# A change to a kernel

A Trainium2 kernel in raw Bass. Each change is traced through the code before it is run; then its result is given, and at the end why.

## The inputs

From the reference program:

~~~python
D_MODEL = 1024
BATCH = 1
SEQ = 128
DEPTH = 4
DEC_BATCH = 1
DEC_SEQ = 256
PAST_LEN = 128
GRID_W = 64
N_MIXERS = 3
N_A = (DEPTH + 2) // 3
N_B = (DEPTH + 1) // 3
N_C = DEPTH // 3
N_MOD = 9
D_FF = ((8 * D_MODEL // 3 + 127) // 128) * 128
EPS = 1e-6
H_A = D_MODEL // 128
DK_A = 128
DV_A = 128
INNER_A = H_A * DV_A
CONV_K = 5
CHUNK = 64
H_B = D_MODEL // 128
DH_B = 64
Q_BLOCK = 128
ROPE_BASE = 10000.0
POOL_WINDOWS = (2, 4, 8, 16)
POOL_GW = D_MODEL // 4
kernel_name = 'hybrid_diffusion_prefix_trunk_step'
F32 = jnp.float32
_drawn_inputs = setup_inputs
def setup_inputs(seed: int = 0) -> dict:
    key = jax.random.key(seed)
    ks = iter(jax.random.split(key, 40))
    D = D_MODEL
    def nrm(shape, s=1.0):
        return jax.random.normal(next(ks), shape, F32) * s
    inp = {}
    inp['x_prompt'] = nrm((BATCH, SEQ, D))
    inp['x_sample'] = nrm((DEC_BATCH, DEC_SEQ, D))
    inp['state_a'] = nrm((DEC_BATCH, N_A, 2, H_A, DK_A, DV_A), 0.1)
    inp['cache_k'] = nrm((DEC_BATCH, N_B, PAST_LEN, H_B, 2 * DH_B))
    inp['cache_v'] = nrm((DEC_BATCH, N_B, PAST_LEN, H_B, 2 * DH_B))
    inp['c'] = nrm((DEC_BATCH, D))
    inp['c_ctx'] = nrm((D,))
    inp['w_mod'] = nrm((DEPTH, D, N_MOD * D), 0.5 * D ** -0.5)
    inp['b_mod'] = nrm((DEPTH, N_MOD * D), 0.01)
    inp['norm_g'] = 1.0 + nrm((DEPTH, 3, D), 0.02)
    inp['ffn_wg'] = nrm((DEPTH, 2, D, D_FF), D ** -0.5)
    inp['ffn_wu'] = nrm((DEPTH, 2, D, D_FF), D ** -0.5)
    inp['ffn_wd'] = nrm((DEPTH, 2, D_FF, D), D_FF ** -0.5)
    inp['a_w_in'] = nrm((N_A, D, 4 * INNER_A + 4 * H_A), D ** -0.5)
    inp['a_conv'] = nrm((N_A, CONV_K, 3 * INNER_A), CONV_K ** -0.5)
    a_val = jax.random.uniform(next(ks), (N_A, 2, H_A), F32, minval=1.0, maxval=16.0)
    inp['a_A_log'] = jnp.log(a_val)
    dt = jnp.exp(jax.random.uniform(next(ks), (N_A, 2, H_A), F32,
                                    minval=math.log(1e-3), maxval=math.log(1e-1)))
    inp['a_dt_bias'] = dt + jnp.log(-jnp.expm1(-dt))
    inp['a_norm_g'] = 1.0 + nrm((N_A, DV_A), 0.02)
    inp['a_w_out'] = nrm((N_A, INNER_A, D), INNER_A ** -0.5)
    inp['b_w_qkv'] = nrm((N_B, D, 3 * H_B * 2 * DH_B), D ** -0.5)
    inp['b_lam'] = nrm((N_B, 4, DH_B), 0.1)
    inp['b_norm_g'] = 1.0 + nrm((N_B, 2 * DH_B), 0.02)
    inp['b_w_out'] = nrm((N_B, H_B * 2 * DH_B, D), (H_B * 2 * DH_B) ** -0.5)
    inp['c_w_pool'] = nrm((N_C, 4, POOL_GW, POOL_GW), POOL_GW ** -0.5)
    inp['c_scale'] = 1.0 + nrm((N_C, D), 0.02)
    inp['final_g'] = 1.0 + nrm((D,), 0.02)
    return inp
def setup_inputs(seed=0):
    import zlib
    import numpy as np
    out = dict(_drawn_inputs(seed))
    spreads = {}
    factors = {'a_norm_g': 8.0, 'b_norm_g': 92.78, 'c_scale': 138.377, 'final_g': 21.105}
    for name, (base, spread) in spreads.items():
        noise = np.random.default_rng([zlib.crc32(name.encode()), seed]).standard_normal(out[name].shape)
        drawn = base * np.exp(spread * noise) if base else spread * noise
        out[name] = __import__('jax').numpy.asarray(drawn.astype(out[name].dtype))
    for name, factor in factors.items():
        out[name] = (out[name] * factor).astype(out[name].dtype)
    return out
~~~

## The kernel

This version passes the check below. Parts that the changes do not touch are left out, as marked.

~~~python
import math
import numpy as np
import concourse.bass as bass
from concourse import mybir
from concourse.alu_op_type import AluOpType as ALU
F32 = mybir.dt.float32
F32R = mybir.dt.float32r
BF16 = mybir.dt.bfloat16
ACT = mybir.ActivationFunctionType
AX = mybir.AxisListType
P = 128
D = 1024
# ... lines 13 to 25 left out
DH = 64
CHANNEL_SPANS = ((0, TP), (TP, T))
PART = KT * P
# ... lines 29 to 35 stand in the diff
AB = 4 * HEADS
MOD_TILES = 2
MOD_UNITS = N_MOD * KT // MOD_TILES
MOD_PROLOGUE = 3 * KT // MOD_TILES
MOD_PER_FFN = 18
MOD_ON_PE = (1, 3, 5, 7, 9)
# ... lines 42 to 94 left out
def build(nc, inp, out, stages=3 * DEPTH):
# ... lines 96 to 149 left out
    def place(name, shape, dtype=F32, at=None):
        size = int(np.prod(shape[1:])) * 4
        if at is None:
            at = top[0]
            top[0] += size + (-size) % 32
        assert at + size <= nc.sbuf_usable_end, (name, at + size, nc.sbuf_usable_end)
        return nc.alloc_sbuf_tensor_at(name, shape, dtype, offset=at)
    region_raw = top[0]
    raw = place("raw", [P, 2, 3, PART])
    region_m = top[0]
# ... lines 160 to 166 left out
    ident = place("ident", [P, P])
# ... lines 168 to 189 left out
    KB = 1024
# ... lines 191 to 197 left out
    silu_g = place("silu_g", [P, 2, T], at=region_r + 36 * KB)
    hidden = place("hidden", [P, 2, T], at=region_r + 39 * KB)
    hid_hi = place("hid_hi", [P, 2, T], F32R, at=region_r + 42 * KB)
    hid_lo = place("hid_lo", [P, 2, T], F32R, at=region_r + 45 * KB)
    final_row = place("final_row", [P, D], at=region_r)
# ... lines 203 to 212 stand in the diff
    blocks = place("blocks", [P, 32, MAPS], at=region_m)
    gcT = place("gcT", [P, 3, P], F32R, at=region_m + 11 * KB)
    halves = place("halves", [P, 3, 2, 64], F32R, at=region_m + 13 * KB)
    two_hot = place("two_hot", [P, MAPS], F32R, at=region_m + 10 * KB + 768)
    qkvz = place("qkvz", [P, 4 * HEADS, T], at=region_r)
    dn_o = place("dn_o", [P, NT, HEADS, P], at=region_r + 24 * KB)
    dn_k = place("dn_k", [P, NT, HEADS, P], at=region_a)
    dn_v = place("dn_v", [P, NT, HEADS, P], at=region_a + 12 * KB)
    state = place("state", [P, 2, HEADS, P], at=region_w)
    att = place("att", [P, MAPS, P], at=region_w + 8 * KB)
# ... lines 223 to 229 stand in the diff
    sub_prod = place("sub_prod", [P, 900], at=region_w + 36 * KB + 4 * 33 * BLK * 4)
    sq_tmp = place("sq_tmp", [P, NT, HEADS, P], at=region_r + 12 * KB)
    at_q = place("at_q", [P, NT, D], at=region_r)
    at_k = place("at_k", [P, NT, D], at=region_r + 12 * KB)
    at_v = place("at_v", [P, NT, D], at=region_r + 24 * KB)
# ... lines 235 to 250 left out
    banks = nc.alloc_psum_tensor("bank", [P, 8, 512], F32)
    ps = [banks[:, i] for i in range(8)]
# ... lines 253 to 298 left out
    bb_set, cc_ready, mask_copied, gathered = (sem(n) for n in ("bb_set", "cc_ready", "mask_copied", "gathered"))
    c0_sq, c0_scaled, o_sq, o_sum, o_root, o_scaled = (sem(n) for n in ("c0_sq", "c0_scaled", "o_sq", "o_sum", "o_root", "o_scaled"))
    w_mm, w_dve, w_act, w_pool = ([sem(f"w_{e}{j}") for j in range(4)] for e in ("mm", "dve", "act", "pool"))
# ... lines 302 to 342 left out
    class Steps:
        def __init__(self, eng, s):
            self.eng, self.s, self.n = eng, s, 0
        def settle(self, ins):
            self.n += 1
            ins.then_inc(self.s, 1)
            self.eng.wait_ge(self.s, self.n)
    CHUNK_OF = ((0, 0), (1, 2), (2, 1))
# ... lines 351 to 354 left out
    def map_at(w, d, quad):
        return 24 * quad + 8 * w + 4 * d
# ... lines 357 to 370 stand in the diff
               ("y4 z4 y5 t4 z5 y6 t5 z6 ks qs vn oi",) * 2),
        "dve": (("c y4 c4 y5 c5 y6 c6 vs o", "c y4 c4 y5 c5 y6 c6 vs"),
                ("y4 c4 y5 c5 y6 c6 r vs st o",) * 2,
                ("y4 c4 y5 c5 y6 c6 r o",) * 2),
        "act": (("b4 b5 vn st",) * 2, ("b4 b5 qs vn",) * 2, ("b4 b5 qs vn",) * 2),
        "pool": (("be vb nc nb",) * 2, ("vb gl nc nb",) * 2, ("vb add",) * 2)}
    def event(engine, j, a, w, name):
        waves = [EVENTS[engine][i][j // 2].split() for i in range(WAVES)]
        return sum(map(len, waves)) * a + sum(map(len, waves[:w])) + waves[w].index(name) + 1
    SM_X, SM_G, SM_GC, SM_TOTAL, SM_EG, SM_GLAST, SM_EKD, SM_NBEG, SM_BETA, SM_B, SM_ABS, SM_NSP = range(12)
    SM_GB, SM_NEG = SM_X, SM_ABS
    def small(which, c, d, quad):
# ... lines 383 to 397 stand in the diff
    block = nc.Block()
    block.__enter__()
    @block.sync
    def _(sp):
        def load_unit(unit):
# ... lines 403 to 412 left out
            if ph.name == "ffn":
                src = inp["ffn_w"][ph.index, bass.ds(unit.local, 1)].rearrange("u p c -> (u p) c")
            elif ph.name == "a_in":
                src = inp["a_in_w"][ph.index // 3, bass.ds(unit.local, 1)].rearrange("u p c -> (u p) c")[:, 0:width]
            elif ph.name == "b_in":
                src = inp["b_in_w"][bass.ds(unit.local, 1)].rearrange("u p c -> (u p) c")
            elif ph.name == "a_out":
                src = inp["a_out_w"][ph.index // 3, :, unit.k * 3 * PART:unit.k * 3 * PART + width]
            elif ph.name == "b_out":
                src = inp["b_out_w"][:, unit.k * 3 * PART:unit.k * 3 * PART + width]
            else:
                src = inp["c_w"]
            sp.dma_start(dst, src).then_inc(raw_landed[unit.slot], 16)
        def load_mod(m, slot, layer, unit):
            sp.wait_ge(*mod_count(m - 1))
            src = inp["mod_w"][layer, bass.ds(unit, 1)].rearrange("u p c -> (u p) c")
            sp.dma_start(mod_raw[:, slot].rearrange("p t c -> p (t c)"), src).then_inc(mod_landed[slot], 16)
        sp.dma_start(cond[:].rearrange("p c k -> p (c k)"), inp["cond"].to_broadcast([P, 2 * D])).then_inc(cond_in, 16)
        sp.dma_start(cond_cols, inp["cond_cols"]).then_inc(cond_in, 16)
        for m in range(MOD_PROLOGUE):
            dst, landed, _ = mod_operand(m)
            src = inp["mod_rows"][MOD_ON_PE.index(m)] if m in MOD_ON_PE else inp["mod_w"][0, m]
            sp.dma_start(dst.rearrange("p t c -> p (t c)"), src).then_inc(landed, 16)
            if m >= MOD_PROLOGUE - 2:
                load_unit(Unit(phases[0], m - MOD_PROLOGUE + 2))
        for stage in range(NORMS):
            for ph in by_stage[stage]:
                if ph.name == "ffn":
                    f = ph.index
                    def load_body(b, first, last):
                        if f == 1 and first:
                            for d in range(2):
                                for quad in range(2):
                                    sp.wait_ge(w_dve[2 * d + quad], event("dve", 2 * d + quad, 0, 2, "o"))
# ... lines 447 to 463 left out
                elif ph.name == "a_out":
                    a = ph.index // 3
                    for quad in range(2):
                        hs = heads_of(quad)
                        for d in range(2):
                            j = 2 * d + quad
                            sp.wait_ge(w_act[j], event("act", j, a, 0, "st"))
# ... lines 471 to 474 left out
                    for j in range(4):
                        sp.wait_ge(w_mm[j], event("mm", j, a, 2, "vn"))
# ... lines 477 to 495 left out
    def _(pool):
        steps = Steps(pool, pool_seq)
        pool.dma_start(cols[:], inp["cols"]).then_inc(consts_in, 16)
        pool.dma_start(ident[:], inp["ident"]).then_inc(consts_in, 16)
        for t in range(NT):
            src = inp["x_prompt"] if t == 0 else inp["x_sample"][(t - 1) * P:t * P]
            pool.dma_start(x[:, t], src).then_inc(x_in, 16)
        pool.dma_start(tri[:], inp["tri"]).then_inc(consts_in, 16)
        pool.dma_start(rope_tab[:], inp["rope_tab"]).then_inc(consts_in, 16)
        pool.dma_start(rows[:], inp["rows"].to_broadcast([P, ROWS])).then_inc(consts_in, 16)
# ... lines 506 to 515 left out
        def residual(r):
            for t in range(NT - 1):
                for half in range(2):
                    span = slice(512 * half, 512 * half + 512)
                    pool.wait_ge(res_prod, 6 * r + 2 * t + half + 1)
# ... lines 521 to 536 left out
        def delta_net(layer):
# ... lines 538 to 541 left out
            pool.dma_start(dn_const[:], inp["dn_const"]).then_inc(mask_in, 16)
# ... lines 543 to 546 left out
            pool.memset(bb[:].rearrange("p g i c -> p g (i c)")[:, :, 0:BLK * BLK:BLK + 1], 1.0).then_inc(bb_set, 1)
            pool.wait_ge(bb_set, a + 1)
            for e, (c, quad) in enumerate(MAP_ORDER[:4]):
                for d in range(2):
# ... lines 551 to 555 left out
                    for b in range(4):
                        rows_of = slice(32 * b, 32 * b + 32)
                        ins = pool.tensor_copy(blocks[rows_of, :, i:i + GROUP].rearrange("p f m -> p m f"),
                                               amap[rows_of, i:i + GROUP, 32 * b:32 * b + 32])
                        if b < 3:
                            steps.settle(ins)
                    ins.then_inc(gathered, 1)
            pool.wait_ge(gathered, 8 * a + 8)
            def mm(j, w, name):
# ... lines 565 to 571 stand in the diff
                    i = map_at(wave_of(c, d), d, quad)
                    pool.wait_ge(decay_exp, N_DECAY * a + 2 * (N_MAP + e) + d + 1)
                    pool.tensor_tensor(att[:, i:i + GROUP], att[:, i:i + GROUP], kq_copy[e][:], ALU.mult).then_inc(att_done, 1)
            def scaled_values(j, w, dst):
                d, quad = divmod(j, 2)
# ... lines 577 to 588 stand in the diff
            spread_next(0)
            for w in range(1, WAVES):
                for j in range(4):
                    mm(j % 2, 0, "oi") if w == 1 else mm(j, w - 1, "oi")
                    scaled_values(j, w, W_O[w][j])
                if w == 2:
                    for j in range(4):
                        pool.wait_ge(w_dve[j], event("dve", j, a, 1, "o"))
# ... lines 597 to 602 left out
                for j in range(4):
                    d, quad = divmod(j, 2)
                    hs = heads_of(quad)
                    if w == 1:
                        mm(j, 1, "qs")
                        pool.tensor_tensor(state[:, d, hs], state[:, d, hs], small(SM_GLAST, CHUNK_OF[1][d], d, quad),
                                           ALU.mult).then_inc(w_pool[j], 1)
                    else:
                        other = 2 * (1 - d) + quad
                        pool.wait_ge(w_act[j], event("act", j, a, 2, "qs"))
                        pool.wait_ge(w_dve[other], event("dve", other, a, 1, "o"))
                        pool.tensor_tensor(W_O[2][j], W_O[2][j], dn_o[:, CHUNK_OF[2][d], heads_of(quad)], ALU.add).then_inc(w_pool[j], 1)
# ... lines 615 to 621 left out
        for r in range(NORMS):
# ... lines 623 to 633 left out
            if r == NORMS - 1:
                pool.wait_ge(gate_mm, 4 * NORMS)
                pool.dma_start(final_row[:], inp["final_g"].to_broadcast([P, D])).then_inc(final_in, 16)
# ... lines 637 to 642 left out
    def _(act):
        steps = Steps(act, act_seq)
        def round_part(unit, q):
# ... lines 646 to 653 left out
            act.activation(split_hi[:, unit.slot, q, 0:w], raw[:, unit.slot, q, 0:w], ACT.Copy).then_inc(hi_ready, 1)
# ... lines 655 to 670 left out
        def gate_rows(r, rows=range(4), banks=range(4)):
            for i, bank in zip(rows, banks):
                act.wait_ge(gate_mm, 4 * r + i + 1)
                act.activation(gate_bc[:, i // 2, (i % 2) * 512:(i % 2) * 512 + 512], ps[bank][:], ACT.Copy).then_inc(gate_ready, 1)
# ... lines 675 to 714 left out
        def ffn(ph, r):
            f = ph.index
            s0 = FT * f
            def body(b, first, last):
                for u in range(2):
# ... lines 720 to 739 left out
                    act.activation(hid_hi[:, par], hidden[:, par], ACT.Copy).then_inc(hid_hi_done, 1)
# ... lines 741 to 747 left out
        def proj_a(ph):
            a = ph.index // 3
            def copy_padded(i, w, unit, q):
# ... lines 751 to 763 left out
                act.activation(scratch[:, 2 + w % 2, 0:CONV_OUT], scratch[:, w % 2, 0:CONV_OUT], ACT.Copy, scale=weight).then_inc(first_tap, 1)
# ... lines 765 to 788 left out
            for k in range(8, ph.units):
                unit = Unit(ph, k)
                nxt = Unit(ph, k + 1) if k + 1 < ph.units else None
                for q in range(3):
# ... lines 793 to 798 left out
                    act.activation(qkvz[:, i], ps[PROJ_BANK[i % 3]][:, 0:T], ACT.Copy).then_inc(tile_used, 1)
# ... lines 800 to 806 left out
            def turned_values(heads):
                for h in heads:
                    act.wait_ge(tokT_done, 16 * a + h + 1)
                    act.activation(dn_v[:, :, h], ps[2 + h % 2][:, 0:T].rearrange("p (c e) -> p c e", c=NT), ACT.Copy).then_inc(tok_v, 1)
# ... lines 811 to 820 left out
            act.activation(gcT[:], ps[5][:, 0:T].rearrange("p (i c) -> p i c", i=3), ACT.Copy).then_inc(gcT_copied, 1)
# ... lines 822 to 824 left out
            act.activation(flat(SM_EKD), flat(SM_EKD), ACT.Exp).then_inc(decay_out, 1)
        def delta_net(layer):
# ... lines 827 to 840 left out
            for e, (c, quad) in enumerate(MAP_ORDER):
                act.wait_ge(kq_mm, N_MAP * a + e + 1)
                act.activation(kq_copy[e][:].rearrange("p h c -> p (h c)"), ps[6 + e % 2][:], ACT.Copy).then_inc(kq_copied, 1)
# ... lines 844 to 846 left out
            for h in range(HEADS):
                act.wait_ge(tokT_done, 16 * a + HEADS + h + 1)
                act.activation(dn_k[:, :, h], ps[2 + h % 4][:, 0:T].rearrange("p (c e) -> p c e", c=NT), ACT.Copy).then_inc(tok_k, 1)
            act.activation(qkvz[:, 24:32].rearrange("p h t -> p (h t)"), qkvz[:, 24:32].rearrange("p h t -> p (h t)"),
                           ACT.Silu).then_inc(z_ready, 1)
# ... lines 852 to 861 stand in the diff
                    act.wait_ge(w_dve[j], event("dve", j, a, w, "r"))
                    for h in range(GROUP):
                        at = GROUP * quad + h
                        ins = act.activation(W_O[w][j][:, h], ps[4 + j][:, P * h:P * h + P], ACT.Copy,
                                             scale=dn_small[:, SM_EG, CHUNK_OF[w][d], d, at:at + 1])
                    ins.then_inc(w_act[j], 1)
                for j in range(4):
                    mm(j, "vn")
                    act.activation(W_Y[j][:].rearrange("p h c -> p (h c)"), ps[j if w else 4 + j][:], ACT.Copy).then_inc(w_act[j], 1)
                for j in range(0 if w else 4):
                    d, quad = divmod(j, 2)
                    mm(j, "ds")
                    act.activation(state[:, d, heads_of(quad)].rearrange("p h c -> p (h c)"), ps[4 + j][:], ACT.Copy).then_inc(w_act[j], 1)
            for j in OUT_ORDER:
                d, quad = divmod(j, 2)
                act.wait_ge(w_dve[j], event("dve", j, a, 2, "o"))
                t = CHUNK_OF[2][d]
                act.activation(sq_tmp[:, t, heads_of(quad)], dn_o[:, t, heads_of(quad)], ACT.Square).then_inc(o_sq, 1)
        def tail(layer, kind, out_ph):
# ... lines 881 to 883 left out
            for h in range(HEADS):
# ... lines 885 to 887 left out
                else:
# ... lines 889 to 891 left out
                    act.activation(row, ps[6 + h % 2][:, 0:T], ACT.Copy, scale=at_small[:, AT_NORM:AT_NORM + 1]).then_inc(on_ready, 1)
                    act.wait_ge(on_ready, HEADS * layer + h + 1)
                act.activation(xT_hi[:, h], row, ACT.Copy).then_inc(ohi_ready, 1)
# ... lines 895 to 899 left out
        def attention(ph, out_ph):
# ... lines 901 to 917 left out
            for h in range(HEADS):
                act.wait_ge(head_tr, 2 * h + 1)
                act.activation(qT[:, h], ps[h % 2][:, 0:T], ACT.Copy, scale=DH ** -0.5).then_inc(q_head, 1)
# ... lines 921 to 925 left out
            for i in range(items + 2):
# ... lines 927 to 936 left out
                if i >= 2:
# ... lines 938 to 942 left out
                    act.activation(probT[:, par, 0:keys], ps[4 * par + 2][:, 0:keys], ACT.Copy).then_inc(pT_copied, 1)
# ... lines 944 to 993 left out
    def _(dve):
        steps = Steps(dve, dve_seq)
# ... lines 996 to 1120 left out
        def residual(r, last_unit):
            dve.wait_ge(gate_ready, 4 * r + 4)
            for i in range(2 * NT):
                t, half = divmod(i, 2)
# ... lines 1125 to 1135 left out
        def proj_a(ph):
            a = ph.index // 3
            def convolve(i, w):
                dve.wait_ge(first_tap, 24 * a + i + 1)
                for tap in range(1, CONV):
                    weight = cols[:, bass.ds(COL_CONV + 24 * CONV * a + CONV * i + tap, 1)]
                    for part, (lo, hi) in enumerate(CONV_PARTS):
                        src, dst = scratch[:, w % 2, lo + tap:hi + tap], scratch[:, 2 + w % 2, lo:hi]
                        if tap > 1:
                            dve.wait_ge(conv_step, CONV_STEPS * (24 * a + i) + len(CONV_PARTS) * (tap - 2) + part + 1)
                        dve.scalar_tensor_tensor(dst, src, weight, dst, ALU.mult, ALU.add).then_inc(conv_step, 1)
# ... lines 1147 to 1202 left out
            dve.tensor_tensor(two_hot[:], ident[:, 0:MAPS], ident[:, 64:64 + MAPS], ALU.add).then_inc(two_hot_ready, 1)
# ... lines 1204 to 1214 left out
            dve.tensor_tensor(flat(SM_EKD), flat(SM_TOTAL), flat(SM_GC), ALU.subtract).then_inc(decay_in, 1)
            dve.wait_ge(decay_out, a + 1)
            dve.scalar_tensor_tensor(flat(SM_NBEG), flat(SM_BETA), -1.0, flat(SM_EG), ALU.mult, ALU.mult).then_inc(small_ready, 1)
        def delta_net(layer):
            a = layer // 3
            def bank(i):
                return ps[i][:].rearrange("p (h c) -> p h c", h=GROUP)
# ... lines 1222 to 1224 left out
            for e, (c, quad) in enumerate(MAP_ORDER):
                dve.wait_ge(kk_mm, N_MAP * a + e + 1)
                for d in range(2):
# ... lines 1228 to 1230 left out
                    if e >= 4:
                        for b in range(4):
                            rows_of, of_block = slice(32 * b, 32 * b + 32), slice(32 * b, 32 * b + 32)
                            dve.tensor_tensor(blocks[rows_of, :, i:i + GROUP].rearrange("p f m -> p m f"), bank(e % 2)[rows_of, :, of_block],
                                              decay_ring[n % 3][rows_of, :, of_block], ALU.mult)
                    dve.tensor_tensor(amap[:, i:i + GROUP], bank(e % 2), decay_ring[n % 3][:], ALU.mult).then_inc(amap_done, 1)
# ... lines 1237 to 1249 left out
            for part in range(2):
                b4 = bb[:, 2 * part:2 * part + 2]
                dve.transpose(cc[:, part], b4.rearrange("p h i c -> p i h c"))
                ins = dve.transpose(bc[:, part], b4.rearrange("p h i c -> p c h i"))
            ins.then_inc(cc_ready, 1)
# ... lines 1255 to 1261 stand in the diff
                at = HEADS * t + GROUP * quad
                dve.wait_ge(o_sq, 4 * a + n + 1)
                dve.tensor_reduce(sumsq[:, at:at + GROUP], sq_tmp[:, t, heads_of(quad)], AX.X, ALU.add).then_inc(o_sum, 1)
            def normalised(n):
                d, quad = divmod(OUT_ORDER[n], 2)
                t, heads = CHUNK_OF[2][d], heads_of(quad)
                dve.wait_ge(o_root, 5 * a + n + 2)
                r = rstd[:, HEADS * t + heads.start:HEADS * t + heads.stop].rearrange("p (h o) -> p h o", o=1).to_broadcast([P, GROUP, P])
                dve.tensor_tensor(dn_o[:, t, heads], dn_o[:, t, heads], r, ALU.mult).then_inc(o_scaled, 1)
# ... lines 1271 to 1290 stand in the diff
                for j in range(4 if w else 0):
                    d, quad = divmod(j, 2)
                    mm(j, "ks")
                    dve.wait_ge(w_pool[j], event("pool", j, a, w, "vb"))
                    for h in range(GROUP):
                        at = GROUP * quad + h
                        ins = dve.scalar_tensor_tensor(W_Y[j][:, h], bank(j)[:, h], dn_small[:, SM_NBEG, CHUNK_OF[w][d], d, at:at + 1], W_O[w][j][:, h],
                                                       ALU.mult, ALU.add)
                    ins.then_inc(w_dve[j], 1)
# ... lines 1300 to 1306 stand in the diff
                        mm(quad, "oi")
                        dve.tensor_copy(dn_o[:, 0, heads_of(quad)], bank(quad)).then_inc(w_dve[quad], 1)
                if w == 1:
                    for j in range(4):
# ... lines 1311 to 1313 left out
                        dve.wait_ge(w_pool[j], event("pool", j, a, 1, "gl"))
                        dve.tensor_tensor(state[:, d, hs], state[:, d, hs], bank(4 + j), ALU.add).then_inc(w_dve[j], 1)
                for n, j in enumerate(OUT_ORDER if w else ()):
# ... lines 1317 to 1320 left out
                    if w == 1:
                        dve.wait_ge(w_act[j], event("act", j, a, 1, "qs"))
                    else:
                        dve.wait_ge(w_pool[j], event("pool", j, a, 2, "add"))
                    dve.tensor_tensor(dn_o[:, CHUNK_OF[w][d], heads_of(quad)], W_O[w][j], bank(j), ALU.add).then_inc(w_dve[j], 1)
# ... lines 1326 to 1338 left out
        def tail(layer, kind, out_ph):
# ... lines 1340 to 1342 left out
            for h in range(HEADS):
# ... lines 1344 to 1351 left out
                dve.tensor_tensor(xT_lo[:, h], row, f32(xT_hi[:, h]), ALU.subtract).then_inc(oT_ready, 1)
# ... lines 1353 to 1501 left out
    def _(pe):
# ... lines 1503 to 1654 left out
        def turn_tokens(a, tiles):
            for h in tiles:
# ... lines 1657 to 1662 left out
                at, bank = (16 + h, 2 + h % 2) if h < HEADS else (h, 2 + h % 4)
# ... lines 1664 to 1666 left out
        def delta_net(layer):
# ... lines 1668 to 1670 left out
            def k_of(c, head):
                return qkvz[:, HEADS + head, c * P:(c + 1) * P]
            def four(bank, lhsT, rhs):
# ... lines 1674 to 1683 stand in the diff
                if e >= 2:
                    pe.wait_ge(amap_done, 2 * N_MAP * a + 2 * e - 2)
                keys = lambda h: k_of(c, GROUP * quad + h)
                four(e % 2, keys, keys).then_inc(kk_mm, 1)
            def query_map(e):
# ... lines 1689 to 1691 left out
                four(6 + e % 2, lambda h: k_of(c, GROUP * quad + h), lambda h: q_of(c, GROUP * quad + h)).then_inc(kq_mm, 1)
            def exponents(n, which, mask):
                c, quad = MAP_ORDER[n % (2 * N_MAP) // 2]
                d, bank = n % 2, 2 + n % 4
# ... lines 1696 to 1722 left out
            for e in range(N_MAP):
                query_map(e)
                for d in range(2):
                    exponents(2 * N_MAP + 2 * e + d, 2, above if d else below)
            pe.wait_ge(decay_exp, N_DECAY * (a + 1))
            turn_tokens(a, range(HEADS, 2 * HEADS))
# ... lines 1729 to 1735 stand in the diff
                po = lambda j, name, at=w: pe.wait_ge(w_pool[j], event("pool", j, a, at, name))
                def y_product(j, lev):
                    d, quad = divmod(j, 2)
# ... lines 1739 to 1741 left out
                    elif w == 0:
                        dv(j, "c")
                    else:
                        po(j, "nc", w - 1)
# ... lines 1746 to 1754 stand in the diff
                        ac(j, f"b{lev - 1}")
                    elif w == 0:
                        po(j, "be")
                    else:
                        po(j, "nb", w - 1)
                        if w == 1:
                            ac(j, "st", 0)
# ... lines 1762 to 1782 stand in the diff
                    if w == 1:
                        pe.wait_ge(state_in, 16 * 2 * (a + 1))
                    for j in range(4):
# ... lines 1786 to 1788 left out
                        four(j, lambda h: k_of(CHUNK_OF[w][d], GROUP * quad + h), lambda h: state[:, d, GROUP * quad + h]).then_inc(w_mm[j], 1)
                    for j in range(4):
                        d, quad = divmod(j, 2)
                        dv(j, "c6")
                        four(4 + j, lambda h: q_of(CHUNK_OF[w][d], GROUP * quad + h), lambda h: state[:, d, GROUP * quad + h]).then_inc(w_mm[j], 1)
                for j in range(4):
                    if w:
                        dv(j, "r")
# ... lines 1797 to 1807 stand in the diff
                        for h in range(GROUP):
                            for d in range(2):
                                j = 2 * d + quad
                                ins = pe.matmul(ps[quad][:, h * P:(h + 1) * P], att[:, map_at(0, d, quad) + h], W_Y[j][:, h],
                                                start=d == 0, stop=d == 1)
                        ins.then_inc(w_mm[quad], 1)
                else:
                    for j in OUT_ORDER:
                        ac(j, "vn")
                        i = map_at(w, j // 2, j % 2)
                        four(j, lambda h: att[:, i + h], lambda h: W_Y[j][:, h]).then_inc(w_mm[j], 1)
        def tail(layer, out_ph, o):
# ... lines 1820 to 1822 left out
            def turn(h):
                if h % GROUP == 0:
                    if o is dn_o:
                        pe.wait_ge(o_scaled, 4 * (layer // 3) + 3 + h // GROUP)
                    else:
                        pe.wait_ge(ohat_ready, NT + h // GROUP)
                if o is at_o and h == 1:
                    pe.wait_ge(ao_copied, NT * HEADS)
                if h >= 2:
                    pe.wait_ge(on_ready, HEADS * layer + h - 1)
                for t in range(NT):
                    ins = pe.transpose(ps[6 + h % 2][:, t * P:(t + 1) * P], o[:, t, h], ident[:])
                ins.then_inc(otr_ready, 1)
# ... lines 1836 to 1852 left out
        def attention(ph):
# ... lines 1854 to 1871 left out
            for h in range(HEADS):
# ... lines 1873 to 1879 left out
                for t in range(NT + 1):
                    src = at_k[:, t, c] if t < NT else past_k[:, c]
# ... lines 1882 to 1886 left out
            for i in range(items + 3):
                if i < items:
# ... lines 1889 to 1893 left out
                    for c in range(2):
                        half = slice(DH * c, DH * c + DH)
                        ins = pe.matmul(ps[4 * par + c][:, 0:n], qT[half, h, t * P:(t + 1) * P], kT[half, h, keys], start=True, stop=True)
                    ins.then_inc(score_done, 1)
                if 2 <= i < items + 2:
                    j = i - 2
                    par, tiles = j % 2, 1 if j < HEADS else NT
# ... lines 1901 to 1917 left out
        def pooling(ph):
# ... lines 1919 to 1921 left out
            def means(k):
# ... lines 1923 to 1925 left out
                rows_of = [xhat[:, t, k * P:(k + 1) * P] for t in range(NT)]
# ... lines 1927 to 1987 left out
def shape_constants():
    i, j = np.meshgrid(np.arange(P), np.arange(P), indexing="ij")
# ... lines 1990 to 1999 stand in the diff
    nf = DH // 4
    inv = (np.float32(10000.0) ** (-np.arange(nf, dtype=np.float32) / np.float32(nf))).astype(np.float32)
    tok = np.arange(TS)
    row = (tok // 64).astype(np.float32)[:, None] * inv
# ... lines 2004 to 2021 left out
def lay_out(a):
# ... lines 2023 to 2035 left out
    for s in range(2):
        tiles = by_tile(a["a_w_in"][s][:, :4 * D], 4 * KT)
# ... lines 2038 to 2041 left out
    rows_of = lambda w: f(w.reshape(KT, P, D).transpose(1, 0, 2).reshape(P, KT * D))
# ... lines 2043 to 2061 left out
def program(nc, arrays, stages=3 * DEPTH):
    inp = {n: nc.dram_tensor(n, list(v.shape), F32, kind="ExternalInput").ap() for n, v in arrays.items()}
# ... lines 2064 to 2075 left out
~~~

## The check

Each version is built for the chip and then run in the instruction-level simulator with its race detector on. The run must end, and the outputs must be finite and agree with the reference within bounds. A version can fail by a data race, a semaphore race, a deadlock, NaN or inf, wrong values, a read of memory that it has not written, or a refusal by the build. The simulator fills memory that was never written with NaN and refuses most reads of bytes that still belong to an earlier tile.

## Change 1, to the kernel above

~~~diff
--- before.py
+++ after.py
@@ -29,7 +29,8 @@
 POOL_WINDOWS = (2, 4, 8, 16)
 GROUP = 4
 LEVELS = (4, 5, 6)
-FIRST, SECOND = slice(0, P // 2), slice(P // 2, P)
+HALF = P // 2
+FIRST, SECOND = slice(0, HALF), slice(HALF, P)
 WAVES = 3
 MAPS = 48
 BLK = 16
@@ -203,10 +204,10 @@
     mod_junk = place("mod_junk", [P, D], at=region_r + 8 * KB)
     mod_at = [region_w + 8 * KB * i for i in range(6)] + [region_a + 8 * KB * i for i in range(4)]
     mod_first = [place(f"mod_first{i}", [P, MOD_TILES, D], at=at) for i, at in enumerate(mod_at)]
-    dn_const = place("dn_const", [P, 11 * BLK * 4], at=region_m + 8 * KB)
-    level_mask = [dn_const[:, P * i:P * i + P] for i in range(len(LEVELS))]
-    block_mask = dn_const[:, 3 * P:4 * P]
-    neg_ident, above, below = (dn_const[:, 4 * P + 64 * i:4 * P + 64 * i + 64].bitcast(BF16) for i in range(3))
+    dn_const = place("dn_const", [P, 6 * HALF], at=region_m + 8 * KB)
+    level_mask = [dn_const[:, HALF * i:HALF * i + HALF] for i in range(2)]
+    block_mask = dn_const[:, 2 * HALF:3 * HALF]
+    neg_ident, above, below = (dn_const[:, HALF * i:HALF * i + HALF].bitcast(BF16) for i in (3, 4, 5))
     cc = place("cc", [P, 2, BLK, 32], at=region_m)
     bc = place("bc", [P, 2, BLK, 32], at=region_m + 4 * KB)
     kq_copy = [place(f"kq_copy{i}", [P, GROUP, P], at=region_r + (24 + 2 * i) * KB) for i in range(6)]
@@ -223,7 +224,12 @@
     amap = place("amap", [P, MAPS, P], at=region_raw)
     wk_at = [region_w + (32 + 2 * i) * KB for i in range(8)] + [region_r + (48 + 2 * i) * KB for i in range(3)] + [region_m + 13 * KB]
     wk = [place(f"wk{i}", [P, GROUP, P], at=at) for i, at in enumerate(wk_at)]
+    W_S = wk[0:4]
+    packed = lambda slots: [wk[s][:].rearrange("p (u h) c -> p u (h c)", u=2)[:, u].rearrange("p (h c) -> p h c", h=GROUP)
+                            for s in slots for u in range(2)]
+    P_C, P_B = packed((4, 5)), packed((6, 7))
     W_Y = wk[8:12]
+    P_Y = packed((8, 9, 10, 11))[::2]
     decay_ring = wk[8:11]
     lb = place("lb", [P, 4, 33 * BLK], at=region_w + 32 * KB)
     bb = place("bb", [P, 4, BLK, BLK], at=region_w + 32 * KB + 4 * 33 * BLK * 4)
@@ -357,14 +363,10 @@
     def of_wave(maps, w, j):
         i = map_at(w, j // 2, j % 2)
         return maps[:, i:i + GROUP]
-    W_C = [[wk[j][:] for j in range(4)]] + [[of_wave(amap, w, j) for j in range(4)] for w in range(2)]
-    W_B = [[wk[4 + j][:] for j in range(4)], [wk[4 + j][:] for j in (0, 1)] + [wk[j][:] for j in (2, 3)],
-           [wk[4 + j][:] for j in (0, 1)] + [of_wave(amap, 0, j) for j in (2, 3)]]
+    W_V = [[of_wave(amap, w, j) for j in range(4)] for w in range(2)]
     first_sq = att[:, 0:HEADS]
     W_O = [None] + [[of_wave(att, w, j) for j in range(4)] for w in range(2)]
     OUT_ORDER = (2, 3, 0, 1)
-    def solved(w, j):
-        return (W_B if j >= 2 else W_C)[w][j]
     EVENTS = {
         "mm": (("y4 z4 y5 t4 z5 y6 t5 z6 vn ds oi", "y4 z4 y5 t4 z5 y6 t5 z6 vn ds"),
                ("y4 z4 y5 t4 z5 y6 t5 z6 ks qs vn ds oi",) * 2,
@@ -383,15 +385,15 @@
         v = dn_small[:, which, c, d, GROUP * quad:GROUP * quad + GROUP]
         return v.rearrange("p (h o) -> p h o", o=1).to_broadcast([P, GROUP, P])
     def per_head(ap):
-        return ap.rearrange("p (o c) -> p o c", o=1).to_broadcast([P, GROUP, P])
+        return ap.rearrange("p (o c) -> p o c", o=1).to_broadcast([P, GROUP, HALF])
     def heads_of(quad):
         return slice(GROUP * quad, GROUP * quad + GROUP)
     def expanded(eng, tile, compact, j, w, block_mask):
         d, quad = divmod(j, 2)
         i = map_at(w, d, quad)
         part, m = (0, i) if i < 32 else (1, i - 16)
-        src = compact[:, part, :, m:m + GROUP].rearrange("p i (h o) -> p h o i", o=1).to_broadcast([P, GROUP, P // BLK, BLK])
-        mask = block_mask.rearrange("p (o b i) -> p o b i", o=1, i=BLK).to_broadcast([P, GROUP, P // BLK, BLK])
+        src = compact[:, part, :, m:m + GROUP].rearrange("p i (h o) -> p h o i", o=1).to_broadcast([P, GROUP, HALF // BLK, BLK])
+        mask = block_mask.rearrange("p (o b i) -> p o b i", o=1, i=BLK).to_broadcast([P, GROUP, HALF // BLK, BLK])
         return eng.tensor_tensor(tile.rearrange("p h (b i) -> p h b i", i=BLK), src, mask, ALU.mult)
     def tail_index(layer):
         return layer - (layer > 2)
@@ -565,7 +567,11 @@
                 pool.wait_ge(w_mm[j], event("mm", j, a, w, name))
             pool.wait_ge(cc_ready, a + 1)
             for j in range(4):
-                expanded(pool, W_B[0][j], bc, j, 0, block_mask).then_inc(w_pool[j], 1)
+                expanded(pool, P_B[j], bc, j, 0, block_mask).then_inc(w_pool[j], 1)
+            pool.wait_ge(w_pool[3], event("pool", 3, a, 0, "be"))
+            for j in range(4):
+                rows_of, cols_of = (SECOND, FIRST) if j < 2 else (FIRST, SECOND)
+                steps.settle(pool.memset(W_S[j][rows_of, :, cols_of], 0.0))
             for e, (c, quad) in enumerate(MAP_ORDER):
                 pool.wait_ge(kq_copied, N_MAP * a + e + 1)
                 for d in range(2):
@@ -577,12 +583,10 @@
                 c = CHUNK_OF[w][d]
                 pool.tensor_tensor(dst, dn_v[:, c, heads_of(quad)], small(SM_BETA, c, d, quad), ALU.mult).then_inc(w_pool[j], 1)
             def spread_next(w):
-                for j in range(4):
-                    mm(j, w, "y6")
-                    expanded(pool, W_C[w + 1][j], cc, j, w + 1, block_mask).then_inc(w_pool[j], 1)
-                for j in range(4):
-                    mm(j, w, "z6")
-                    expanded(pool, W_B[w + 1][j], bc, j, w + 1, block_mask).then_inc(w_pool[j], 1)
+                for compact, tiles in ((cc, P_C), (bc, P_B)):
+                    for j in range(4):
+                        mm(j, w, "z6")
+                        expanded(pool, tiles[j], compact, j, w + 1, block_mask).then_inc(w_pool[j], 1)
             for j in range(4):
                 mm(j, 0, "z6")
                 scaled_values(j, 0, W_Y[j][:])
@@ -852,10 +856,18 @@
             for w in range(WAVES):
                 def mm(j, name):
                     act.wait_ge(w_mm[j], event("mm", j, a, w, name))
-                for lev in LEVELS[:-1]:
-                    for j in range(4):
-                        mm(j, f"t{lev}")
-                        act.activation(W_B[w][j].rearrange("p h c -> p (h c)"), ps[4 + j][:], ACT.Copy).then_inc(w_act[j], 1)
+                def turned_half(j, rows_of):
+                    return ps[4 + j][rows_of, 0:GROUP * HALF].rearrange("p (h c) -> p h c", h=GROUP)
+                for j in range(4):
+                    mm(j, "t4")
+                    act.activation(P_B[j], turned_half(j, slice(0, P)), ACT.Copy).then_inc(w_act[j], 1)
+                for j in range(4):
+                    mm(j, "t5")
+                    if j < 2:
+                        act.activation(P_B[j][FIRST], turned_half(j, FIRST), ACT.Copy).then_inc(w_act[j], 1)
+                    else:
+                        act.activation(W_S[j][FIRST, :, FIRST], turned_half(j, FIRST), ACT.Copy)
+                        act.activation(W_S[j][SECOND, :, SECOND], turned_half(j, SECOND), ACT.Copy).then_inc(w_act[j], 1)
                 for j in range(4 if w else 0):
                     d, quad = divmod(j, 2)
                     mm(j, "qs")
@@ -1255,7 +1267,7 @@
             dve.wait_ge(cc_ready, a + 1)
             dve.wait_ge(mask_copied, a + 1)
             for j in range(4):
-                expanded(dve, W_C[0][j], cc, j, 0, ps[7][:, 0:P]).then_inc(w_dve[j], 1)
+                expanded(dve, P_C[j], cc, j, 0, ps[7][:, 0:HALF]).then_inc(w_dve[j], 1)
             def squares_summed(n):
                 d, quad = divmod(OUT_ORDER[n], 2)
                 t = CHUNK_OF[2][d]
@@ -1271,20 +1283,27 @@
             for w in range(WAVES):
                 def mm(j, name):
                     dve.wait_ge(w_mm[j], event("mm", j, a, w, name))
+                def half_bank(i, rows_of=slice(0, P)):
+                    return ps[i][rows_of, 0:GROUP * HALF].rearrange("p (h c) -> p h c", h=GROUP)
                 for lev in LEVELS:
                     for j in range(4):
                         mm(j, f"y{lev}")
                         if lev == LEVELS[-1]:
-                            ins = dve.tensor_copy(W_Y[j][FIRST, :, SECOND], bank(j)[FIRST, :, SECOND])
+                            ins = dve.tensor_copy(P_Y[j][FIRST], half_bank(j, FIRST))
                         else:
-                            ins = dve.tensor_tensor(W_Y[j][:], bank(j), per_head(level_mask[lev - LEVELS[0]]), ALU.mult)
+                            ins = dve.tensor_tensor(P_Y[j], half_bank(j), per_head(level_mask[lev - LEVELS[0]]), ALU.mult)
                         ins.then_inc(w_dve[j], 1)
                     for j in range(4):
                         mm(j, f"z{lev}")
-                        keep, of = W_C[w][j], bank(4 + j)
                         if lev == LEVELS[-1]:
-                            keep, of = (W_B[w][j][SECOND, :, FIRST], of[SECOND, :, FIRST]) if j >= 2 else (keep[FIRST, :, SECOND], of[FIRST, :, SECOND])
-                        dve.tensor_tensor(keep, keep, of, ALU.subtract).then_inc(w_dve[j], 1)
+                            rows_of, cols_of = (FIRST, SECOND) if j < 2 else (SECOND, FIRST)
+                            ins = dve.tensor_scalar(W_S[j][rows_of, :, cols_of], half_bank(4 + j, rows_of), -1.0, None, ALU.mult)
+                        elif lev == LEVELS[1] and j < 2:
+                            dve.tensor_tensor(W_S[j][SECOND, :, SECOND], P_C[j][SECOND], half_bank(4 + j, SECOND), ALU.subtract)
+                            ins = dve.tensor_tensor(W_S[j][FIRST, :, FIRST], P_C[j][FIRST], half_bank(4 + j, FIRST), ALU.subtract)
+                        else:
+                            ins = dve.tensor_tensor(P_C[j], P_C[j], half_bank(4 + j), ALU.subtract)
+                        ins.then_inc(w_dve[j], 1)
                     if w == 2 and lev == LEVELS[1]:
                         dve.wait_ge(c0_sq, a + 1)
                         dve.tensor_reduce(sumsq[:, 0:HEADS], first_sq, AX.X, ALU.add).then_inc(o_sum, 1)
@@ -1300,7 +1319,7 @@
                 for j in range(4 if w < 2 else 0):
                     d, quad = divmod(j, 2)
                     dve.wait_ge(w_act[j], event("act", j, a, w, "vn"))
-                    dve.tensor_tensor(solved(w, j), bank(j if w else 4 + j), small(SM_EKD, CHUNK_OF[w][d], d, quad),
+                    dve.tensor_tensor(W_V[w][j], bank(j if w else 4 + j), small(SM_EKD, CHUNK_OF[w][d], d, quad),
                                       ALU.mult).then_inc(w_dve[j], 1)
                 if w == 0:
                     for quad in range(2):
@@ -1674,10 +1693,15 @@
                 for h in range(GROUP):
                     ins = pe.matmul(ps[bank][:, h * P:(h + 1) * P], lhsT(h), rhs(h), start=True, stop=True)
                 return ins
-            def quarter(bank, rows_of, cols_of, lhsT, rhs):
+            def quarter(bank, rows_of, lhsT, rhs):
                 for h in range(GROUP):
-                    out_of = ps[bank][rows_of, h * P + cols_of.start:h * P + cols_of.stop]
+                    out_of = ps[bank][rows_of, h * HALF:(h + 1) * HALF]
                     ins = pe.matmul(out_of, lhsT(h), rhs(h), start=True, stop=True)
+                return ins
+            def diagonal(bank, lhsT, rhs, halves_of=(FIRST, SECOND)):
+                for h in range(GROUP):
+                    for half in halves_of:
+                        ins = pe.matmul(ps[bank][half, h * HALF:(h + 1) * HALF], lhsT(half, h), rhs(half, h), start=True, stop=True)
                 return ins
             def key_map(e):
                 c, quad = MAP_ORDER[e]
@@ -1729,7 +1753,7 @@
             pe.wait_ge(tok_k, HEADS * (a + 1))
             pe.wait_ge(kq_copied, N_MAP * (a + 1))
             pe.wait_ge(small_ready, a + 1)
-            pe.matmul(ps[7][:, 0:P], ident[:], block_mask, start=True, stop=True).then_inc(mask_copied, 1)
+            pe.matmul(ps[7][:, 0:HALF], ident[:], block_mask, start=True, stop=True).then_inc(mask_copied, 1)
             for w in range(WAVES):
                 dv = lambda j, name, at=w: pe.wait_ge(w_dve[j], event("dve", j, a, at, name))
                 ac = lambda j, name, at=w: pe.wait_ge(w_act[j], event("act", j, a, at, name))
@@ -1746,9 +1770,10 @@
                         if w == 2 or d == 0:
                             dv(j, "o", w - 1)
                     if lev == LEVELS[-1]:
-                        quarter(j, FIRST, SECOND, lambda h: amap[SECOND, i + h, FIRST], lambda h: W_C[w][j][SECOND, h, SECOND]).then_inc(w_mm[j], 1)
+                        of = (lambda h: W_S[j][SECOND, h, SECOND]) if j < 2 else (lambda h: P_C[j][SECOND, h])
+                        quarter(j, FIRST, lambda h: amap[SECOND, i + h, FIRST], of).then_inc(w_mm[j], 1)
                     else:
-                        four(j, lambda h: amap[:, i + h], lambda h: W_C[w][j][:, h]).then_inc(w_mm[j], 1)
+                        diagonal(j, lambda half, h: amap[half, i + h, half], lambda half, h: P_C[j][half, h]).then_inc(w_mm[j], 1)
                 def z_product(j, lev):
                     dv(j, f"y{lev}")
                     if lev > LEVELS[0]:
@@ -1762,21 +1787,24 @@
                         else:
                             dv(j, "st", 1)
                     if lev < LEVELS[-1]:
-                        ins = four(4 + j, lambda h: W_B[w][j][:, h], lambda h: W_Y[j][:, h])
+                        ins = diagonal(4 + j, lambda half, h: P_B[j][half, h], lambda half, h: P_Y[j][half, h])
                     elif j < 2:
-                        ins = quarter(4 + j, FIRST, SECOND, lambda h: W_B[w][j][FIRST, h, FIRST], lambda h: W_Y[j][FIRST, h, SECOND])
+                        ins = quarter(4 + j, FIRST, lambda h: P_B[j][FIRST, h], lambda h: P_Y[j][FIRST, h])
                     else:
-                        ins = quarter(4 + j, SECOND, FIRST, lambda h: W_Y[j][FIRST, h, SECOND], lambda h: W_B[w][j][FIRST, h, FIRST])
+                        ins = quarter(4 + j, SECOND, lambda h: P_Y[j][FIRST, h], lambda h: W_S[j][FIRST, h, FIRST])
                     ins.then_inc(w_mm[j], 1)
-                def turn(j):
-                    for h in range(GROUP):
-                        ins = pe.transpose(ps[4 + j][:, h * P:(h + 1) * P], W_C[w][j][:, h], ident[:])
+                def turn(j, lev):
+                    eye = lambda half, h: ident[half, half]
+                    if lev == LEVELS[-1] and j < 2:
+                        ins = diagonal(4 + j, lambda half, h: W_S[j][half, h, half], eye, (FIRST,))
+                    else:
+                        ins = diagonal(4 + j, lambda half, h: P_C[j][half, h], eye)
                     ins.then_inc(w_mm[j], 1)
                 for lev in LEVELS:
                     for j in range(4):
                         y_product(j, lev)
                         if lev > LEVELS[0]:
-                            turn(j)
+                            turn(j, lev)
                     for j in range(4):
                         z_product(j, lev)
                 if w:
@@ -1797,11 +1825,11 @@
                     else:
                         dv(j, "c6")
                         po(j, "vb")
-                    four(j if w else 4 + j, lambda h: solved(w, j)[:, h], lambda h: W_Y[j][:, h]).then_inc(w_mm[j], 1)
+                    four(j if w else 4 + j, lambda h: W_S[j][:, h], lambda h: W_Y[j][:, h]).then_inc(w_mm[j], 1)
                 for j in range(4 if w < 2 else 0):
                     d, quad = divmod(j, 2)
                     dv(j, "vs")
-                    four(4 + j, lambda h: dn_k[:, CHUNK_OF[w][d], GROUP * quad + h], lambda h: solved(w, j)[:, h]).then_inc(w_mm[j], 1)
+                    four(4 + j, lambda h: dn_k[:, CHUNK_OF[w][d], GROUP * quad + h], lambda h: W_V[w][j][:, h]).then_inc(w_mm[j], 1)
                 pe.wait_ge(att_done, 2 * N_MAP * a + (2 * N_MAP if w else 4))
                 if w == 0:
                     for quad in range(2):
@@ -1990,10 +2018,11 @@
     forward = (i <= j).astype(np.float32)
     tri = np.stack([forward, forward.T], axis=1)
     levels = []
-    for lev in LEVELS:
+    of_halves = lambda m: np.concatenate([m[:HALF, :HALF], m[HALF:, HALF:]], axis=0)
+    for lev in LEVELS[:-1]:
         s = 1 << lev
-        levels.append((((j // s) % 2 == 1) & (i // s == j // s - 1)).astype(np.float32))
-    blocks = (i // BLK == j // BLK).astype(np.float32)
+        levels.append(of_halves((((j // s) % 2 == 1) & (i // s == j // s - 1)).astype(np.float32)))
+    blocks = of_halves((i // BLK == j // BLK).astype(np.float32))
     halves = lambda m: np.ascontiguousarray((m.astype(np.float32).view(np.uint32) >> 16).astype(np.uint16)).view(np.float32)
     masks = [halves(np.where(i == j, -1e30, 0.0)), halves(j > i), halves(j < i)]
     dn_const = np.concatenate(levels + [blocks] + masks, axis=1)
~~~

### Trace

1. The hunks, in order.
   - `HALF = 64` is named.
   - `dn_const` goes from 704 to 384 columns. It now holds two level masks, one block mask and three bf16 masks.
   - `W_S = wk[0:4]`. `P_C` is packed in wk4 and wk5, `P_B` in wk6 and wk7, and `P_Y` in the first half of wk8 to wk11.
   - `W_C`, `W_B` and `solved` go. `W_V` lies in `amap` waves 0 and 1.
   - `per_head` and `expanded` are 64 wide.
   - Pool writes `P_B`, then clears one quadrant of each `W_S`. `spread_next` waits for z6 in both passes.
   - ACT: b4 and b5 are packed. b5 with j>=2 goes to `W_S`.
   - DVE: c, y, c4, c5 and c6 are packed, and vs goes to `W_V`.
   - PE: `quarter` is packed and `diagonal` is new. The mask matmul is 64 wide, and vn and ds have new operands.
   - Host: `of_halves` builds the masks.

2. Constants. The host row is 2·64 + 64 + 3·64 = 384 columns, since 128 bf16 values pack into 64 floats. The tile is `6 * HALF` = 384. The level masks sit at 0 and 64, the block mask at 128, and the bf16 masks at 192, 256 and 320, in the host's order of -1e30 identity, `j > i`, `j < i`. The tile takes 1536 bytes from region_m+8 KB and ends below `two_hot` at 10 KB+768. `level_mask` is indexed only for lev 4 and 5, because lev 6 takes the `tensor_copy` branch. Closed.

3. Packed views. wk is [128,4,128]. `"p (u h) c -> p u (h c)", u=2` gives two runs of 256 floats, each split into h=4, c=64. So `P_C[0..3]` are wk4 low, wk4 high, wk5 low, wk5 high, with no overlap. `[::2]` on eight views leaves four `P_Y`, one per `W_Y[j]`. In `expanded` the shapes are [128,4,4,16] for source, mask and tile. The mask row of partition p marks block (p mod 64)//16, which agrees with `of_halves`. Closed.

4. Do the new homes collide with `lb`, `bb` or `sub_prod`? From region_w+32 KB, `lb` takes bytes 0–8448, `bb` 8448–12544, `sub_prod` 12544–16144. `W_S` lies on `lb`; `P_C` lies on the end of `lb` and on `bb`; `P_B` lies on the end of `bb` and on `sub_prod`. Pool waits `cc_ready, a + 1` before `P_B` and `W_S`; DVE waits the same before `P_C`. That increment is on the last transpose of `bb`, the end of the printed substitution. The substitution's own lines are left out.

5. Counts. Pool wave 0 is "be vb nc nb". The loops give one be, then vb, then all nc, then all nb, so each j sees that order. The added wait for be on `w_pool[3]` is met by Pool's own earlier increment. The memsets add `pool_seq` increments through `settle`, which counts them itself. ACT b5 gives one increment per j: with j>=2 only the second activation carries it, and ScalarE's queue is strict FIFO. DVE c5 with j<2 likewise puts its one increment on the second instruction. No event shifts.

6. Can the later nc wait starve PE? `spread_next` formerly waited y6 for nc and z6 for nb; now both wait z6. In wave w, z6 needs y6, b5 and earlier events, none of them nc of that same call. In the next wave, y4 waits `po(j, "nc", w - 1)`. No cycle follows.

7. Wave 0, j=0, by hand. y4: `diagonal` writes bank 0 columns 0–255, A_half^T·C_half per half. DVE masks it into `P_Y`. z4 is P_B^T·Y in bank 4; c4 subtracts in `P_C`. At lev 5, y5 waits c4; the turn writes bank 4 as P_C^T through the identity. ACT b4 fills all of `P_B[0]` after t4, and t4 follows z4's read. z5 waits b4. c5 with j<2 writes both diagonal blocks of `W_S` and leaves `P_C` alone. y6 reads `W_S` SECOND/SECOND; the turn reads only FIRST/FIRST; b5 fills `P_B[FIRST]`; z6 gives C11·A21^T·C22 in rows FIRST; c6 writes its negative at FIRST/SECOND. The memset cleared SECOND/FIRST. All four quadrants are defined.

8. j=2. c5 stays in place in `P_C`. y6 takes `P_C[SECOND]`, giving A21^T·C22. t5 turns both halves, and ACT puts both in `W_S`. z6 has stationary `P_Y[FIRST]` and moving `W_S[FIRST, h, FIRST]`, so C22^T·A21·C11^T lands in rows SECOND. c6 reads bank 6 rows SECOND and writes SECOND/FIRST; the cleared quadrant is FIRST/SECOND. The off-diagonal target formerly held zero, as the block mask left it, so scaling by -1 equals the former subtraction. Dropping cross-half products at lev 4 and 5 loses nothing, since C is block diagonal and the mask stays within halves.

9. Who orders the memset before vn? vn of wave 0 waits `po(j, "vb")`. Pool issues vb after four settled memsets. Later waves never write the zero quadrant. The memset is not ordered against b5 or c5 of wave 0, but the rectangles share no byte: j=2 has FIRST rows with columns 64–127 against columns 0–63. It closes on disjointness.

10. Reuse across waves. nc overwrites `P_C` after z6: every `P_C` reader (y, turns, and DVE c4 and c5, which y5 and y6 wait for) precedes z6. nb overwrites `P_B` likewise. c5 of wave 1 writes `W_S` after z5 of wave 1, behind vn of wave 0 in PE order; matmuls complete in program order by the Trainium skill's TensorE page. `P_Y` of the next wave follows y4, itself after oi's read of `W_Y`. vn needs the diagonal from ACT: z6 already waited `ac(j, f"b{lev - 1}")`.

11. Is `amap` free for `W_V`? vs of wave 0 overwrites maps 0–3 (j=0) after ACT's vn, hence after y6, their last read. ds reads `W_V` after `dv(j, "vs")`. The sync loads for `a_out` sit under a wait on vn of wave 2, which follows ds of wave 1 and y6 of wave 2. Closed.

12. PSUM. `diagonal` alternates row tiles (0,0) and (64,64) in one bank. The PSUM page quotes that different row tiles may not access the same bank at once; the measured error is for one bank × quadrant, and these outputs are in quadrants 0–1 and 2–3. A residual risk stays for a detector that works by whole bank. `start=True` clears bits only in the written quadrants, and each product is single-step. DVE reads 256 columns, all written, with one PSUM input each time. Mask bank 7 is read before j=3's y4, which the first write there, z4, waits for.

13. Legality. Every sliced operand starts at partition 0 or 64, input and output alike. Pool touches no PSUM. `tensor_scalar(..., -1.0, None, ALU.mult)` is an ordinary PSUM-to-SBUF form.

14. No fault was found. The riskiest new access is vn's full read of `W_S`, assembled by Pool, ACT and DVE; `po(j, "vb")`, `dv(j, "c6")` and z6's b5 wait close it. The remaining doubts are the row tiles sharing a bank and the interleaved unordered rectangles of step 9. The forecast is a pass.

Verdict before the run: it passes the check (chance of passing: 80 in 100).

### Result

The version passed the check. It also gave the right result on a Trainium2 chip.

## Why change 1 passed

A near version failed with a data race:

~~~text
RaceCondition: Serialization hazard (Pool instruction with Q7 core 4 writing SBUF partitions 64-79 then Pool instruction with Q7 core 0 writing SBUF partitions 64-79): the earlier instruction is Pool instruction #73 and engine Pool is only synchronized with Pool instructions through #69 when the current instruction issues; two Q7 cores both reading, or both writing, the same 16 SBUF partitions at the same time can corrupt data and hang the Pool engine (seen on trn2 hardware). Make the Pool engine wait for the earlier instruction's completion before it issues the current one.
Earlier instruction:
[cut]
~~~

From that version to this one:

~~~diff
--- before.py
+++ after.py
@@ -569,7 +569,8 @@
             for j in range(4):
                 expanded(pool, P_B[j], bc, j, 0, block_mask).then_inc(w_pool[j], 1)
+            pool.wait_ge(w_pool[3], event("pool", 3, a, 0, "be"))
             for j in range(4):
                 rows_of, cols_of = (SECOND, FIRST) if j < 2 else (FIRST, SECOND)
-                pool.memset(W_S[j][rows_of, :, cols_of], 0.0)
+                steps.settle(pool.memset(W_S[j][rows_of, :, cols_of], 0.0))
             for e, (c, quad) in enumerate(MAP_ORDER):
                 pool.wait_ge(kq_copied, N_MAP * a + e + 1)
~~~

The place that could most easily have broken is the set of Pool memsets that clear a quadrant of `W_S`. For j=0 and 1, `rows_of` is `SECOND`, so the operand starts at partition 64. Q7 cores are counted from that start, so core 0 writes partitions 64-79. The preceding `expanded(pool, P_B[j], ...)` spans 128 partitions from 0, so there core 4 writes 64-79. The tiles share no byte; the hazard is two cores on the same 16 partitions. This rule comes from the message; the GPSIMD page adds that consecutive Pool instructions are no barrier between cores.

The near version's message gives exactly that pair of cores. The pair is likely the last expansion (#73) and the first memset: Pool was synchronized through #69, and four expansions follow the `gathered` wait.

`pool.wait_ge(w_pool[3], event("pool", 3, a, 0, "be"))` waits for the fourth expansion. Each core takes instructions in order, so the earlier three are done as well.

`steps.settle(...)` makes Pool wait after each memset. Without it the full-height `att` product, with core 4 on 64-79, could meet core 0's j=0 or j=1 memset. A version with the added wait but no settling: not run.

The trace in hindsight. Steps 7 to 10 carried the forecast, through data flow and byte reuse. None of them names the Q7 core hazard: step 5 checks only that the added wait is met, and step 9 closes the memsets on "disjointness" of bytes, which does not answer a hazard on partitions. 

Step 7's "y5 waits c4" and step 11's placing of the `a_out` loads rest partly on left-out lines. Step 4 leaves the substitution's own lines open. The simulator pass settles step 12's doubt about the detector and row tiles sharing a bank, and step 9's about unordered rectangles. The right chip result is one observation and gives no timing guarantee.

To carry over. When a Pool instruction on a partition slice is placed beside one with another start partition, count the Q7 cores from each start and check for a completion wait on both sides, even if the tiles share no byte.
